# A change to a kernel

A Trainium2 kernel in raw Bass. Each change is traced through the code before it is run; then its result is given, and at the end why.

## The inputs

From the reference program:

~~~python
D_MODEL = 1024
BATCH = 1
SEQ = 256
DEPTH = 2
GRID_W = 64
CTX_LEN = 256
EPS = 1e-6
F_FLOOR = 1e-20
N_MOD = 6
HG_WIDTH = 512
HG_HEADS = 4
HG_DIM = HG_WIDTH // HG_HEADS
CHUNK = 16
SC_WIDTH = 512
SC_HALF = SC_WIDTH // 2
CONV_W = 3
IN_COLS = 5 * HG_WIDTH + 3 * SC_WIDTH
SPLITS = tuple(HG_WIDTH * i for i in range(1, 6)) + (5 * HG_WIDTH + SC_WIDTH, 5 * HG_WIDTH + 2 * SC_WIDTH)
PEER_HEADS = 8
PEER_QDIM = 256
PEER_HALF = PEER_QDIM // 2
N_KEYS = 128
N_EXPERTS = N_KEYS * N_KEYS
PEER_TOPK = 16
PEER_BLOCK = 128
DEPTH_2 = 4
N_MIXERS = 3
N_META = 16
NORM_EPS = 1e-6
FOX_HEADS = 16
FOX_HEAD_DIM = D_MODEL // FOX_HEADS
FOX_Q_BLOCK = 128
FOX_IN = 4 * D_MODEL + FOX_HEADS
GLA_HEADS = 4
GLA_DK = D_MODEL // 2 // GLA_HEADS
GLA_DV = D_MODEL // GLA_HEADS
GLA_GATE_RANK = 16
GLA_GATE_NORMALIZER = 16.0
GLA_CHUNK = 64
GLA_QK = GLA_HEADS * GLA_DK
GLA_V = GLA_HEADS * GLA_DV
GLA_IN = 2 * GLA_QK + 2 * GLA_V + GLA_GATE_RANK
GDN_HEADS = 8
GDN_DK = 128
GDN_DV = 128
def setup_inputs(seed=0):
    out = dict(first_inputs(seed))
    for name, value in second_inputs(seed + 1).items():
        if name != "x":
            out[name + "_2"] = value
    return out
def setup_inputs(seed=0):
    import zlib
    import numpy as np
    out = dict(_drawn_inputs(seed))
    spreads = {}
    factors = {'ctx': 2.673,
     'c_ctx': 3.692,
     'fox_q_gain_2': 8.0,
     'fox_k_gain_2': 8.0,
     'gla_o_gain_2': 4.93,
     'gdn_o_gain_2': 7.38}
    for name, (base, spread) in spreads.items():
        noise = np.random.default_rng([zlib.crc32(name.encode()), seed]).standard_normal(out[name].shape)
        drawn = base * np.exp(spread * noise) if base else spread * noise
        out[name] = __import__('jax').numpy.asarray(drawn.astype(out[name].dtype))
    for name, factor in factors.items():
        out[name] = (out[name] * factor).astype(out[name].dtype)
    return out
~~~

## The kernel

This version passes the check below. Parts that the changes do not touch are left out, as marked.

~~~python
import numpy as np
from collections import namedtuple
from contextlib import ExitStack, contextmanager
import concourse.bass as bass
from concourse import mybir
from concourse.alu_op_type import AluOpType as ALU
F32 = mybir.dt.float32
F32R = mybir.dt.float32r
I32 = mybir.dt.int32
U32 = mybir.dt.uint32
ACT = mybir.ActivationFunctionType
AX = mybir.AxisListType.X
P = 128
D = 1024
KD = D // P
EPS = 1e-6
SEQ = 256
TWO = 2 * SEQ
DEPTH = 2
HG_HEADS = 4
GRID_W = 64
PEER_HEADS = 8
TOPK = 16
N_KEYS = 128
SEL = PEER_HEADS * TOPK
LEVELS = 7
META = 16
T2 = META + SEQ
TILES2 = ((0, 128), (128, 128), (256, 16))
FOX_HEADS = 16
DK_FOX = 64
GDN_HEADS = 8
D_FF = 2816
KF = D_FF // P
RING = 6
SPLIT = 3
BANKS = 8
NEG = -1e30
SMALL = {}
def small_columns():
    at = 0
    for name, n in (("c_ctx", KD), ("c", KD), ("b_mod", DEPTH * 48), ("norm1_g", DEPTH * KD),
                    ("norm2_g", DEPTH * KD), ("conv_w", DEPTH * 12), ("lb_logits", DEPTH * 8),
                    ("final_g", KD), ("norm_mix_2", 4 * KD), ("norm_ffn_2", 4 * KD),
                    ("fox_q_gain_2", 2), ("fox_k_gain_2", 2), ("gla_b_alpha_2", 4),
                    ("gla_o_gain_2", 2), ("gdn_conv_w_2", 96), ("gdn_o_gain_2", 1)):
        SMALL[name] = (at, n)
        at += n
    return at
N_SMALL = small_columns()
CONST = {}
def const_columns():
    at = 0
    for name, n in (("ident", P), ("ones", P), ("ones64", P), ("causal", 3 * P), ("decay_incl", P),
                    ("decay_strict", P), ("fwd", LEVELS * P), ("iota", TOPK), ("pick", FOX_HEADS), ("fold", 2)):
        CONST[name] = (at, n)
        at += n
    return at
N_CONST = const_columns()
def constants():
    c = np.zeros((P, N_CONST), np.float32)
    def put(name, value):
        a, n = CONST[name]
        c[:, a:a + n] = value
    i = np.arange(P)
    put("ident", np.eye(P))
    put("ones", 1.0)
    put("ones64", (i[:, None] // 64) == (i[None, :] // 64))
    put("causal", np.concatenate([np.zeros((P, 2 * P)), np.where(i[None, :] > i[:, None], NEG, 0.0)], 1))
    put("decay_incl", np.where(i[:, None] > i[None, :], NEG, 0.0))
    put("decay_strict", np.where(i[:, None] < i[None, :], 1.0, 0.0))
    both = np.zeros((P, LEVELS + 1, P), np.int32)
    fwd = np.zeros((P, LEVELS, P), np.float32)
    for l in range(LEVELS):
        m = 1 << l
        same = (i[:, None] // (2 * m)) == (i[None, :] // (2 * m))
        left = (i // m) % 2 == 0
        fwd[:, l] = same & left[:, None] & ~left[None, :]
        both[:, l] = same & (left[:, None] != left[None, :])
    both[:, LEVELS] = np.eye(P)
    put("fwd", fwd.reshape(P, -1))
    put("iota", np.arange(TOPK)[None, :])
    put("pick", sum((i[:, None] == np.arange(FOX_HEADS)[None, :] + r) for r in (0, 64)))
    put("fold", (i[:, None] % 2) == np.arange(2)[None, :])
# ... lines 85 to 100 stand in the diff
class Order:
    def __init__(self, eng, sem):
        self.eng, self.sem, self.n = eng, sem, 0
    def __call__(self, ins):
        self.n += 1
        ins.then_inc(self.sem, 1)
        self.eng.wait_ge(self.sem, self.n)
def load_tables(act):
    act.preload_act_table_set("natural_log_exp_and_others")
def plan_weights(a):
    units = []
    def chunks(w, order):
        for c in order:
            units.append((w[c], w.shape[-1]))
    for l in range(DEPTH):
        chunks(a.w_mod[l], range(48))
    for l in range(DEPTH):
        chunks(a.w_in[l], range(32))
        chunks(a.w_out[l], range(8))
        chunks(a.peer_wq[l], range(16))
    for i in range(4):
        kind, j = i % 3, i // 3
        w_in, extra, w_out = {0: (a.fox_w_in_2, a.fox_w_f, a.fox_w_out_2), 1: (a.gla_w_in_2, a.gla_w_a, a.gla_w_out_2),
                              2: (a.gdn_w_in_2, a.gdn_w_ab, a.gdn_w_out_2)}[kind]
        chunks(w_in[j], range(w_in.shape[1]))
        chunks(extra[j], range(extra.shape[1]))
        chunks(w_out[j], range(8))
        gate_up = a.w_gate_up_2[i]
        for c in range(KF):
            chunks(gate_up, (c, KF + c))
        for c in range(KD):
            for k0 in range(0, KF, KD):
                n = min(KD, KF - k0) * P
                units.append((a.w_down_2[i][c][:, k0 * P:k0 * P + n], n))
    return units
def load_unit(k, sp, u):
    if u < len(k.units):
        src, n = k.units[u]
        sp.dma_start(k.ring[:, u % RING, 0:n], src).then_inc(k.landed[u % RING], 16)
class Norm:
    signals = "squares added sum logged root scaled shifted"
    def __init__(self, k, x, T, gain, shift, out):
        self.k, self.x, self.T, self.gain, self.shift, self.out = k, x, T, gain, shift, out
    def place(self, es):
        k, T = self.k, self.T
        self.sq = self.out
        self.total = sbuf(k, es, "total", [P, T])
        self.rstd = self.total
        self.bank = k.bank[BANKS - 1][:, 0:T]
    def done(self, s):
        return s.scaled if self.shift is None else s.shifted
    def act_squares(self, act, s):
        for c in range(KD):
            act.activation(self.sq[:, c, :], self.x[:, c, :], ACT.Square).then_inc(s.squares, 1)
    def act_root(self, act, s):
        act.wait_ge(s.sum, 1)
        act.activation(self.rstd[:, :], self.bank, ACT.Ln, scale=1.0 / D, bias=self.k.eps[:, 0:1]).then_inc(s.logged, 1)
        act.wait_ge(s.logged, 1)
        act.activation(self.rstd[:, :], self.rstd[:, :], ACT.Exp, scale=-0.5).then_inc(s.root, 1)
    def act_shift(self, act, s, c):
        if self.shift is not None:
            act.wait_ge(s.scaled, c + 1)
            for (t0, n, g), (_, _, b) in zip(self.gain(c), self.shift(c)):
                part = self.out[:, c, t0:t0 + n]
                last = act.activation(part, part, ACT.Identity, bias=b, scale=g)
            last.then_inc(s.shifted, 1)
    def pe_sum(self, pe, s):
        pe.wait_ge(s.added, KD - 1)
        pe.matmul(self.bank, self.k.ones, self.total[:, :], start=True, stop=True).then_inc(s.sum, 1)
    def dve_add(self, dve, s):
        for c in range(1, KD):
            dve.wait_ge(s.squares, c + 1)
            if c > 1:
                dve.wait_ge(s.added, c - 1)
            dve.tensor_tensor(self.total[:, :], self.sq[:, 0, :] if c == 1 else self.total[:, :], self.sq[:, c, :],
                              ALU.add).then_inc(s.added, 1)
    def dve_scale(self, dve, s, c):
        if c == 0:
            dve.wait_ge(s.root, 1)
        if self.shift is not None:
# ... lines 181 to 202 left out
def project(k, name, outs, x, evict, by=None, extra="", finish=None, split_x=None, norm=None, tables=False):
    by = by or (lambda c: c % 2)
    first, n_units = k.used, sum(o[0] for o in outs)
    k.used += n_units
    before = k.done
    k.done += n_units
# ... lines 209 to 213 left out
    with ExitStack() as es, stage(k, name, signals) as (block, s):
# ... lines 215 to 264 left out
        def _(act):
# ... lines 266 to 268 left out
            def begin(first_units):
# ... lines 270 to 274 left out
                if split_x is None:
                    for t in range(KT):
                        if norm is not None:
                            norm.act_shift(act, s, t)
                            act.wait_ge(norm.done(s), t + 1)
# ... lines 280 to 335 left out
def modulation(k):
    with ExitStack() as es:
        cond = sbuf(k, es, "cond", [P, KD, 2])
        parts = sbuf(k, es, "parts", [P, KD, 2, 2], F32R)
        with stage(k, "cond", "done high") as (block, s):
            @block.scalar
            def _(act):
                act.activation(cond[:, :, 0], k.small("c_ctx"), ACT.Silu)
                act.activation(cond[:, :, 1], k.small("c"), ACT.Silu).then_inc(s.done, 1)
                act.wait_ge(s.done, 1)
# ... lines 346 to 350 left out
        n_units, first = DEPTH * 48, k.used
        n_groups = n_units // 4
        k.used += n_units
# ... lines 354 to 1741 left out
        before = norm("norm_mix_2", i)
# ... lines 1743 to 1857 left out
~~~

## The check

Each version is built for the chip and then run in the instruction-level simulator with its race detector on. The run must end, and the outputs must be finite and agree with the reference within bounds. A version can fail by a data race, a semaphore race, a deadlock, NaN or inf, wrong values, a read of memory that it has not written, or a refusal by the build. The simulator fills memory that was never written with NaN and refuses most reads of bytes that still belong to an earlier tile.

## Change 1, to the kernel above

~~~diff
--- before.py
+++ after.py
@@ -85,16 +85,16 @@
     return c, both.reshape(P, -1)
 class Program:
     def __init__(self, nc):
-        self.nc, self.stages, self.used, self.done = nc, 0, 0, 0
+        self.nc, self.stages, self.used, self.done, self.old_signals = nc, 0, 0, 0, []
 @contextmanager
 def stage(k, name, signals):
     k.stages += 1
     sems = [k.nc.alloc_semaphore(f"{name}_{s}_{k.stages}") for s in signals.split()]
+    if k.old_signals:
+        k.nc.clear_and_free_semaphores(k.old_signals)
+    k.old_signals = sems
     with k.nc.Block(no_gpsimd_drain=True) as block:
         yield block, namedtuple("Signals", signals)(*sems)
-    if sems:
-        k.nc.clear_and_free_semaphores(sems)
-    k.nc.all_engine_barrier()
 def sbuf(k, es, name, shape, dtype=F32):
     k.stages += 1
     return es.enter_context(k.nc.sbuf_tensor(f"{name}_{k.stages}", shape, dtype))
~~~

### Trace

1. Hunk by hunk. `Program.__init__` gains the attribute `old_signals`, an empty list. In `stage`, the clear of a stage's semaphores moves from after its own Block to the opening of the next stage, after that stage's `alloc_semaphore` calls and before its Block. The closing `k.nc.all_engine_barrier()` goes. No tile, PSUM bank, shape or index changes; only the handful of semaphores per stage and one barrier.

2. The new sequence, first trips. Stage 1 allocates set S1; `old_signals` is `[]`, so there is no clear; then `k.old_signals = sems` and Block 1 runs. Stage 2 allocates S2 while S1 is still held, so S2 is disjoint from S1. Then S1 is cleared and freed, and Block 2 runs on S2. Stage 3 allocates S3, which may reuse S1's numbers, clears S2, and runs Block 3. The sets alternate from then on.

3. Can the clear of S1 hit a wait of stage 1 still pending? The instructions before the clear are those of Block 1. The old code also placed `clear_and_free_semaphores(sems)` straight after the `with k.nc.Block(...)` with nothing between. Only the allocation calls, which emit host-side bookkeeping, now stand there. So whatever joins the engines between the Block body and the clear is still there: the clear's position relative to Block 1's body has not moved. The removed barrier stood after the clear and never protected this side.

4. Can an increment of stage 2 land on S1 before the clear? With the barrier gone, ScalarE may start, say, `act.activation(...).then_inc(s.squares, 1)` while the clear is still executing. That increment names a semaphore of S2, and S2 was allocated before S1 was freed. The order of lines `sems = [k.nc.alloc_semaphore(...)]` then `clear_and_free_semaphores(k.old_signals)` closes this. The reversed order would have handed out S1's numbers at once and raced.

5. Can stage 3 use a reused S1 number before its clear is done? The clear is issued ahead of Block 2 on its engine. For an engine to reach Block 3 it must pass the end of Block 2, where all engines join. The join is inferred from the earlier code: there, a clear following a Block would otherwise have been unordered with the other engines' `wait_ge`. The clearing engine reaches that join after the clear, so S1 is zero before Block 3 starts. `no_gpsimd_drain=True` drops a GpSimd drain, but the old barrier likewise followed the clear with no drain shown, so a sequencer-level clear orders as before. The Trainium skill does not say how this Block joins.

6. Did the removed barrier also order data? Consider `modulation`: `parts` is written in stage "cond" and read later, and `sbuf` memory is released and reused across stages. `Norm.place` also takes `k.bank[BANKS - 1]` each time. The PSUM page of the Trainium skill warns that two engines on one bank and quadrant collide, so a bank shared by two stages needs a real order. The Block's own end join gives it; the second barrier came directly after with only the clear between. Nothing but semaphore clearing relied on it.

7. An empty signal string: `"".split()` gives `[]`, so `old_signals` becomes `[]` and the next stage skips the clear. The preceding set was already cleared at the empty stage's opening. Its reuse one stage later still has the empty stage's Block between. For nested stages, the inner one would clear the outer's live set; `modulation` and `project` each open one stage in the printed lines, and none is printed inside another Block.

8. Semaphore space: two sets are now live together. The limit is 256 per core, per the overview of the Trainium skill. `Norm.signals` has 7 names and "done high" has 2; the ring uses `landed`, 6 entries. The largest signal strings are in left-out lines, so the total cannot be formed, but pairs of stages of this scale stay far below 256.

9. The end of the program: the last stage's set is never cleared. No later stage waits on it, so no wait is met wrongly in one run. Persistent semaphores such as `k.landed` are not in `sems` and keep their running counts.

10. Weighing. No wait lost its increment, so no deadlock arises. The riskiest access is the reuse of a freed number two stages later, closed by allocating before clearing, with a whole Block between clear and reuse. The residual risks are an end-of-run complaint over uncleared semaphores and the unseen signal counts. The forecast is a pass.

Verdict before the run: it passes the check (chance of passing: 82 in 100).

### Result

The version failed with a data race.

~~~text
RaceCondition: Single-core race (core 0)
READ(key_42) without proper synchronization with prior op WRITE(key_42) which is Pool instruction #6, but this READ is only synchronized with Pool instructions through #4.
Prior Instruction I-2912 :  PL TensorTensor wait:S[gates_keyed_43]>=1 out=[dt.float32@key_42_set:[[2048, 128], [1, 1024]]] in=[dt.float32@key_42_set:[[2048, 128], [1, 1024]], dt.float32@upper_13_set:[[16, 128], [1, 4], [0, 256]]] op=AluOpType.mult 
Current Instruction I-3040 : DVE TensorTensor out=[dt.float32@kh_49_set:[[2048, 128], [1, 1024]]] in=[dt.float32@key_42_set:[[2048, 128], [1, 1024]], dt.float32@key_42_set+1024:[[2048, 128], [1, 1024]]] op=AluOpType.add 
~~~

## Trying a fix

The VectorE add I-3040 reads `key_42` for `kh_49`, but is ordered only after Pool instructions through #4. Pool's I-2912, instruction #6, writes all 1024 columns of `key_42` and waits on `gates_keyed_43`, a semaphore of an earlier stage. Stages pass such data on through the join between them, not through a shared semaphore. `Block(no_gpsimd_drain=True)` asks for no GpSimd drain at its end, so Pool likely reaches that join with #6 in flight. The closing `k.nc.all_engine_barrier()`, which the change removed, came after and evidently covered this. The repair can have Pool's work finished before the Block's join. Letting the Block drain GpSimd does that for every stage, since `stage` is the only printed place that opens a Block, and keeps the deferred clear and the single join.

~~~diff
--- before.py
+++ after.py
@@ -94,5 +94,5 @@
         k.nc.clear_and_free_semaphores(k.old_signals)
     k.old_signals = sems
-    with k.nc.Block(no_gpsimd_drain=True) as block:
+    with k.nc.Block() as block:
         yield block, namedtuple("Signals", signals)(*sems)
 def sbuf(k, es, name, shape, dtype=F32):
~~~

With the drain back, Pool instruction #6 completes before any engine leaves the Block, so the read in the next stage is ordered after it. No tile or semaphore is added, and no wait is moved. The risks are that the Block's drain does not count as completion for the race detector, or that a clear without a barrier behind it races with a reused number, which the first fault may have hidden. The message names only Pool, which favours a pass. Chance of passing: 74 in 100.

The patched version passed the check.

The run confirms that a Block which drains GpSimd orders Pool's write before the read; it was not run on a chip. The patch cures the fault, keeps the deferred clear and leaves the barrier out, but it drains Pool at the end of every stage, where the message names one pair of instructions. "all 1024 columns" is false: a row steps 2048, and the read also starts at `+1024`. The bodies of the two stages are left out; that the semaphore's stage comes before the read's is inferred from the counters in `gates_keyed_43` and `kh_49`.

## Why change 1 failed

The rule, borne out by the failing and the passing run: a Block left with `no_gpsimd_drain=True` does not order Pool's last writes before the next stage's reads. Before the change, the closing barrier supplied that order. The overview of the architecture in the Trainium skill says that engines run in parallel unless a semaphore stands between them. With no wait on Pool's completion, a chip could read stale or half-written `key` values; not run.

The trace in hindsight. Step 6 went wrong: "The Block's own end join gives it" and "Nothing but semaphore clearing relied on it." Step 5 had inferred a full join from the position of the clear, and dismissed the missing drain because the old barrier followed "with no drain shown". The printed flag `no_gpsimd_drain=True` was the sign: by its name it exempts Pool from the Block's closing drain. Step 6 tested `parts` and a PSUM bank, neither shown as Pool output.

Step 3 is no proof of that join: the clear's unmoved position shows only that its old order with Block 1 is kept, not that every engine has finished. Step 5's claim that every engine meets the clearing engine before Block 3 is likewise inferred, not proved, though the patched version keeps the moved clear and passes. Step 10's "riskiest access" looked at semaphores and missed data.

To carry over. When a barrier between Blocks is removed, check each engine that the Block's exit flags exempt, here Pool under `no_gpsimd_drain=True`, and find a wait, a drain (followed by a join with the other engine where the later access is another engine's), or a barrier that drains it between its last accesses and the first conflicting access in a later stage, another engine's or its own: a read of what it wrote, or a write over what it read or wrote.
